# A change to a kernel

A Trainium2 kernel in Tile. Each change is traced through the code before it is run; then its result is given, and at the end why.

## The inputs

From the reference program:

~~~python
D_MODEL = 1024
BATCH = 1
SEQ = 512
DEPTH = 1
HEAD_DIM = 64
ROPE_THETA = 10000.0
NORM_EPS = 1e-6
NEG_INF = -1e30
DIFF_HEADS = 4
DIFF_V_DIM = 2 * HEAD_DIM
DIFF_WIDTH = DIFF_HEADS * DIFF_V_DIM
Q_BLOCK = 128
NSA_HEADS = 8
NSA_KV_GROUPS = 2
NSA_HEADS_PER_GROUP = NSA_HEADS // NSA_KV_GROUPS
NSA_WIDTH = NSA_HEADS * HEAD_DIM
KV_COLS = NSA_KV_GROUPS * HEAD_DIM
CMP_BLOCK = 32
CMP_STRIDE = 16
CMP_HIDDEN = 4 * HEAD_DIM
SLC_BLOCK = 64
SLC_TOPK = 16
WINDOW = 512
NSA_Q_BLOCK = 64
N_BRANCHES = 3
MIX_WIDTH = DIFF_WIDTH + NSA_WIDTH
IN_COLS = 2 * DIFF_HEADS * 2 * HEAD_DIM + DIFF_WIDTH + NSA_WIDTH + 6 * KV_COLS + NSA_HEADS * N_BRANCHES
D_FF = ((8 * D_MODEL + 3 * 256 - 1) // (3 * 256)) * 256
DEPTH_2 = 2
N_EVEN = (DEPTH_2 + 1) // 2
N_ODD = DEPTH_2 // 2
D_CONV_A = D_MODEL // 2
N_FOX_HEADS = (D_MODEL // 2) // HEAD_DIM
D_FOX = N_FOX_HEADS * HEAD_DIM
SHORT_CONV_WIDTH = 3
CONFORMER_CONV_WIDTH = 31
BLOCK_Q = 128
_FF_RAW = -(-8 * D_MODEL // 3)
OFF_GB = 0
def setup_inputs(seed=0):
    out = dict(first_inputs(seed))
    for name, value in second_inputs(seed + 1).items():
        if name != "x":
            out[name + "_2"] = value
    return out
def setup_inputs(seed=0):
    import zlib
    import numpy as np
    out = dict(_drawn_inputs(seed))
    spreads = {}
    factors = {'lambda_q2': 8.0,
     'k_cmp_pos': 8.0,
     'b_pw1_2': 5.798,
     'b_dw_2': 3.237,
     'ln_b_2': 6.635,
     'b_pw2_2': 3.814}
    for name, (base, spread) in spreads.items():
        noise = np.random.default_rng([zlib.crc32(name.encode()), seed]).standard_normal(out[name].shape)
        drawn = base * np.exp(spread * noise) if base else spread * noise
        out[name] = jnp.asarray(drawn.astype(out[name].dtype))
    for name, factor in factors.items():
        out[name] = (out[name] * factor).astype(out[name].dtype)
    return out
~~~

## The kernel

This version passes the check below. Parts that the changes do not touch are left out, as marked.

~~~python
from contextlib import ExitStack
from itertools import chain
import numpy as np
import concourse.bass as bass
import concourse.tile as tile
from concourse import mybir
from concourse._compat import with_exitstack
F32 = mybir.dt.float32
F32R = mybir.dt.float32r
BF16 = mybir.dt.bfloat16
AF = mybir.ActivationFunctionType
ALU = mybir.AluOpType
AX = mybir.AxisListType.X
MUL, ADD, SUB = ALU.mult, ALU.add, ALU.subtract
P = 128
S = 512
D = 1024
KC = D // P
DFF = 2816
NH = DFF // P
THIRDS = ((0, 8), (8, 8), (16, 6))
EPS = 1e-6
LN_EPS = 1e-5
NEG = -1e30
NC = 31
TAPS = 31
DQ, DK, DV, NQ, CK, CV, SK, SV, WK, WV, GT = (
    0, 512, 1024, 1536, 2048, 2176, 2304, 2432, 2560, 2688, 2816)
GB2, GC2, XA2, Q2, K2, V2, F2 = 0, 512, 1024, 1536, 2048, 2560, 3072
def _unit_list():
# ... lines 31 to 36 left out
    for l in range(3):
        u += [(n, l, j) for j in range(NH) for n in ("fg", "fu")]
        u += [("fd", l, t, m) for t in range(3) for m in range(KC)]
    u += [("in2", n, c) for n in ("q", "k", "gb", "gc", "xa") for c in range(4)]
    u += [("vf", i) for i in range(3)] + [("v2", i) for i in range(2)]
    u += [("wo2", k, m) for k in range(2) for m in range(4)]
    u += [("p1a", c) for c in range(8)] + [("p1g", c) for c in range(8)]
    u += [("p2", c) for c in range(8)]
    return {k: i for i, k in enumerate(u)}
UNITS = _unit_list()
COLS = {}
def _col(name, n):
    COLS[name] = (sum(w for _, w in COLS.values()), n)
# ... lines 50 to 52 left out
_col("b_pw1", 16)
_col("w_dw", 8 * TAPS)
_col("w_short", 12)
_col("subln", 1)
# ... lines 57 to 59 left out
NCOLS = sum(w for _, w in COLS.values())
CONST = {}
for _n, _w in (("causal", 128), ("tri", 128), ("bm", 4), ("rowok", 16), ("cmpmask", 512),
               ("cos", 512), ("sin", 512)):
    CONST[_n] = (sum(w for _, w in CONST.values()), _w)
NCONST = sum(w for _, w in CONST.values())
NPT1 = 1
L1_WANT = (0.5,) * 17 + (0.9,)
L2_WANT = (2.5,)
TURN = 1
KD = 15
NPE = (7,) * 5 + (16, 16, 12)
NPOOL = (11,) * 5 + (8, 8, 8)
NSUM = 6
NLATE = 5
CB = 9
NDIAG = max(NPE)
@with_exitstack
def kernel_body(ctx: ExitStack, tc: tile.TileContext, xT, cols_d, const_d, cw2_d, wts, outT):
    nc = tc.nc
    from concourse.masks import make_identity
    ctx.enter_context(tc.manual_schedule(engines={mybir.EngineType.PE}))
    constp = ctx.enter_context(tc.tile_pool(name="const", bufs=1))
    blkp = ctx.enter_context(tc.tile_pool(name="blk", bufs=12))
    rawp = ctx.enter_context(tc.tile_pool(name="raw", bufs=3))
    whp = ctx.enter_context(tc.tile_pool(name="wh", bufs=3))
    tmpp = ctx.enter_context(tc.tile_pool(name="tmp", bufs=7))
    smp = ctx.enter_context(tc.tile_pool(name="sm", bufs=8))
    statp = ctx.enter_context(tc.tile_pool(name="stat", bufs=2))
    accp = ctx.enter_context(tc.tile_pool(name="accp", bufs=1))
    dramp = ctx.enter_context(tc.tile_pool(name="dram", bufs=1, space=bass.MemoryType.DRAM))
    psum = ctx.enter_context(tc.tile_pool(name="psb", bufs=5, space=bass.MemoryType.PSUM))
    psum_s = ctx.enter_context(tc.tile_pool(name="pss", bufs=3, space=bass.MemoryType.PSUM))
    def blk(dt=F32):
        return blkp.tile([P, 4, S], dt, name="B", tag="B")
    def tmp(dt=F32):
        return tmpp.tile([P, S], dt, name="t", tag="t")
    def small(n=16):
        return smp.tile([P, n], F32, name="sm", tag="sm%d" % n)
    def bank(tag="b"):
        return psum.tile([P, S], F32, name=tag, tag="b")
    def sbank():
        return psum_s.tile([P, S], F32, name="s", tag="s")
    FULL = slice(0, S)
    HALF = (slice(0, S // 2), slice(S // 2, S))
    cols = constp.tile([P, NCOLS], F32, name="cols")
    gain0 = constp.tile([P, 8], F32, name="gain0")
    nc.sync.dma_start(out=gain0, in_=cols_d[:, 0:8])
    ident = constp.tile([P, P], F32, name="ident")
    make_identity(nc, ident)
    identb = constp.tile([P, P], BF16, name="identb")
    nc.gpsimd.tensor_copy(identb, ident)
    ones = constp.tile([P, P], F32, name="ones")
    nc.gpsimd.memset(ones, 1.0)
    mhalf = constp.tile([P, 4], F32, name="mhalf")
    nc.gpsimd.memset(mhalf, -0.5)
    maskn = constp.tile([P, P], BF16, name="maskn")
    maskp = constp.tile([P, P], BF16, name="maskp")
    tri = constp.tile([P, P], F32, name="tri")
    def col(name, i=0, n=1):
        o = COLS[name][0] + i
        return cols[:, o:o + n]
    wpools = [whp]
    wcount = [0]
    def wload(key, n=1024, lo=None, pool=None):
        raw = rawp.tile([P, 1024], F32, name="raw", tag="raw")
        nc.sync.dma_start(out=raw[:, :n], in_=wts[UNITS[key], :, :n])
        if pool is None:
            pool = wpools[wcount[0] % len(wpools)]
            wcount[0] += 1
        if pool is blkp:
            t = blk(F32R).rearrange("p c t -> p (c t)")
            hi, lw = t[:, 0:1024], t[:, 1024:2048]
        else:
            hi = pool.tile([P, 1024], F32R, name="whi", tag="whi")
            lw = pool.tile([P, 1024], F32R, name="wlo", tag="wlo")
        nc.scalar.activation(hi[:, :n], raw[:, :n], AF.Copy)
        (lo or nc.vector).tensor_tensor(lw[:, :n], raw[:, :n], hi[:, :n].bitcast(F32), op=SUB)
        return hi, lw
    def mm3(out, terms, start=True, stop=True):
        n = len(terms)
        for k, (ah, al, bh, bl) in enumerate(terms):
            nc.tensor.matmul(out, al, bh, start=start and k == 0, stop=False)
            nc.tensor.matmul(out, ah, bl, start=False, stop=False)
            nc.tensor.matmul(out, ah, bh, start=False, stop=stop and k == n - 1)
    class Act:
        def __init__(self, nch=8):
            self.h = [blk(F32R) for _ in range((nch + 3) // 4)]
            self.l = [blk(F32R) for _ in range((nch + 3) // 4)]
        def hi(self, c, ts=FULL):
            return self.h[c // 4][:, c % 4, ts]
        def lo(self, c, ts=FULL):
            return self.l[c // 4][:, c % 4, ts]
        def put(self, c, src, scale=None, ts=FULL):
            hi, lo = self.hi(c, ts), self.lo(c, ts)
            if scale is None:
                nc.scalar.activation(hi, src, AF.Copy)
                nc.vector.tensor_tensor(lo, src, hi.bitcast(F32), op=SUB)
            else:
                nc.scalar.activation(hi, src, AF.Copy, scale=scale)
                nc.vector.scalar_tensor_tensor(lo, src, scale, hi.bitcast(F32), op0=MUL, op1=SUB)
    def unit_mm(ps, w, act, k0, nk, woff=0, start=True, stop=True, ts=FULL):
        hi, lo = w
        mm3(ps, [(hi[:, woff + j * P:woff + (j + 1) * P], lo[:, woff + j * P:woff + (j + 1) * P],
                  act.hi(k0 + j, ts), act.lo(k0 + j, ts)) for j in range(nk)], start, stop)
    def unit_gen(ps, w, act, nk=KC, k0=0, woff=0, step=1, ts=FULL):
        for j in range(0, nk, step):
            n = min(step, nk - j)
            unit_mm(ps, w, act, k0 + j, n, woff + j * P, j == 0, j + n == nk, ts)
            yield 0.65 * n * (ts.stop - ts.start) / S
    def token_gen(ps, act, i, wv, step, n):
        for k in range(0, KC, 2):
            token_mm(ps, act, i, wv, step, n, (k, k + 1))
            yield 0.65 * n / 256
    def run(gen):
        for _ in gen:
            pass
    class Weave:
        def __init__(self, fill):
            self.fill = fill
            self.credit = 0.0
            self.over = False
        def want(self, t):
            self.credit += t
            while self.credit > 0 and not self.over:
                c = next(self.fill, None)
                if c is None:
                    self.over = True
                else:
                    self.credit -= c
        def until(self, cond):
            while not cond() and not self.over:
                c = next(self.fill, None)
                if c is None:
                    self.over = True
                else:
                    self.credit -= c
    class Start:
        def __init__(self, keys, pools):
            self.w = [wload(k, pool=p) for k, p in zip(keys, pools)]
            self.ps = None
        def step(self, act, k, ts):
            if self.ps is None:
                self.ps = [bank("mm") if n < 3 else sbank() for n in range(len(self.w))]
            for w, ps in zip(self.w, self.ps):
                o = slice(k * P, (k + 1) * P)
                mm3(ps[:, ts], [(w[0][:, o], w[1][:, o], act.hi(k, ts), act.lo(k, ts))], k == 0, k == KC - 1)
    class Stat:
        def __init__(self):
            self.acc = accp.tile([P, S], F32, name="acc", tag="acc")
            self.n = {}
            self.extra = [[], []]
        def add(self, src, ts=FULL, last=False):
            key = ts.start, ts.stop
            if last:
# ... lines 215 to 226 left out
            if ts == FULL:
                self.n["any"] = 1
    def colsum(srcs, tiles=range(4)):
        ps = sbank()
        for i in tiles:
            for k, s in enumerate(srcs):
                nc.tensor.matmul(ps[:, i:i + 1], s[:, i * P:(i + 1) * P], ones[:, 0:1],
                                 start=k == 0, stop=k == len(srcs) - 1)
        return ps
    def bcast(src, tiles=range(4)):
        ps = sbank()
        for i in tiles:
            nc.tensor.transpose(ps[:, i * P:(i + 1) * P], src[:, i:i + 1].to_broadcast([P, P]), ident)
        return ps
    class Rstd:
        def __init__(self, stat):
            self.stat = stat
            self.rc = statp.tile([P, 4], F32, name="rc", tag="rc")
            self.R = statp.tile([P, S], F32, name="R", tag="R")
        def one(self, h):
            t = slice(2 * h, 2 * h + 2)
            ps = colsum([self.stat.acc] + self.stat.extra[h], range(2 * h, 2 * h + 2))
            ms = small(4)
            nc.vector.tensor_scalar(ms[:, t], ps[:, t], 1.0 / D, EPS, op0=MUL, op1=ADD)
            nc.gpsimd.tensor_tensor(self.rc[:, t], ms[:, t], mhalf[:, t], op=ALU.pow)
        def two(self, h):
            pr = bcast(self.rc, range(2 * h, 2 * h + 2))
            nc.scalar.activation(self.R[:, HALF[h]], pr[:, HALF[h]], AF.Copy)
        def within(self, gen, n1, n2):
            n = 0
            for _ in gen:
                n += 1
                if n == n1:
                    self.one(0)
                    self.one(1)
                if n == n2:
                    self.two(0)
                    self.two(1)
# ... lines 265 to 270 left out
        def post(c, h):
            ts = HALF[h]
            x = xs[c // 4][:, c % 4, ts]
            t = tmp()
            nc.vector.scalar_tensor_tensor(t[:, ts], f[c // 4][:, c % 4, ts], col(gpost, c), rs.R[:, ts],
                                           op0=MUL, op1=MUL)
            (nc.gpsimd if c % 2 else nc.vector).tensor_tensor(x, x, t[:, ts], op=ADD)
            if gpre:
                act.put(c, x, scale=col(gpre, c), ts=ts)
                st.add(x, ts)
            else:
                nc.sync.dma_start(out=outT[c * P:(c + 1) * P, ts], in_=x)
        def go(c, h):
            if gpre:
                start.step(act, c, HALF[h])
# ... lines 286 to 314 left out
    def out_first(key, kh, act, f, lo=None):
        for mp in range(4):
            w = wload((key, kh, mp), lo=lo)
            for mi in range(2):
                m = mp * 2 + mi
                ps = bank("mm")
                yield from unit_gen(ps, w, act, 4, 0, mi * 512)
                nc.scalar.activation(f[m // 4][:, m % 4, :], ps, AF.Copy)
    def out_second(key, kh, act, f, xs, gpost, gpre, start_keys, start_pools, pre_keys, last=iter(())):
        fst = Stat()
        tail = []
# ... lines 326 to 334 left out
        def add(ps, m, ts):
            fm = f[m // 4][:, m % 4, ts]
            nc.vector.tensor_tensor(fm, ps[:, ts], fm, op=ADD)
            fst.add(fm, ts, last=m == 7)
# ... lines 339 to 343 left out
                def unit(ts, m=mp * 2 + mi, mi=mi, w=w):
                    ps = bank("mm")
                    yield from unit_gen(ps[:, ts], w, act, 4, 0, mi * 512, ts=ts)
                    add(ps, m, ts)
                tail.append(lambda h, unit=unit: unit(HALF[h]))
        return transition(tail, fst, f, xs, gpost, gpre, start_keys, start_pools, pre_keys)
    dscr = dramp.tile([8, 2, P, NDIAG * P], F32, name="dscr")
    def diag_jobs(pool):
        wsp = pool.tile([P, 2, 8 * TAPS], F32R, name="wsp")
# ... lines 353 to 366 left out
    def ffn(l, xs, start, act, st, gpost, gpre, start_keys, start_pools, pre_keys=None, extra=None):
        rs = Rstd(st)
        R = rs.R
        wys = ExitStack()
        wyp = wys.enter_context(tc.tile_pool(name="wy", bufs=1))
# ... lines 372 to 375 left out
        def pair(j):
            res = []
            for n in ("fg", "fu"):
                w = pre.pop((n, l, j), None) or wload((n, l, j))
                ps = bank("mm")
                yield from unit_gen(ps, w, act, step=2)
                res.append(ps)
            pairs[j] = res
# ... lines 384 to 410 left out
                def down(ts, m=m, w=w, hid=hid, nj=nj, t=t):
                    ps = bank("mm")
                    yield from unit_gen(ps[:, ts], w, hid, nj, ts=ts)
                    fm = f[m // 4][:, m % 4, ts]
                    if t == 0:
                        nc.scalar.activation(fm, ps[:, ts], AF.Copy)
                    else:
                        nc.vector.tensor_tensor(fm, ps[:, ts], fm, op=ADD)
                    if t == 2:
                        fst.add(fm, ts, last=m == 7)
# ... lines 421 to 427 left out
    class PT:
        def __init__(self, pool, i):
            self.h = pool.tile([P, 1408], F32R, name="pth%d" % i)
            self.l = pool.tile([P, 1408], F32R, name="ptl%d" % i)
            for t in (self.h, self.l):
                nc.gpsimd.memset(t[:, 0:P].bitcast(F32), 0.0)
        AV = ((0, 640, 512, 0), (1, 256, 384, 128), (2, 1152, 256, 256), (3, 0, 256, 256))
        def fill(self, p):
            def piece(parts, off):
                ps = bank("pt")
                for n, (i, kb) in enumerate(parts):
                    nc.tensor.transpose(ps[:, n * P:(n + 1) * P], p[i][:, kb * P:(kb + 1) * P], ident)
                n = len(parts) * P
                nc.scalar.activation(self.h[:, off:off + n], ps[:, :n], AF.Copy)
                nc.vector.tensor_tensor(self.l[:, off:off + n], ps[:, :n], self.h[:, off:off + n].bitcast(F32), op=SUB)
            piece([(i, 0) for i in range(4)], 640)
            piece([(3, 3), (1, 1), (2, 1), (3, 1)], P)
            piece([(2, 2), (3, 2)], 1152)
        def av(self, out, passes, start, stop):
            n = 0
            for kb, off, w, q0 in self.AV:
                for lhs, which in passes:
                    rhs = (self.h if which == "h" else self.l)[:, off:off + w]
                    nc.tensor.matmul(out[:, q0:], lhs(kb), rhs, start=start and n == 0,
                                     stop=stop and n == 4 * len(passes) - 1)
                    n += 1
    def scores(q, k1, k2, i, mask):
        n = (i + 1) * P
        w = max(256, n)
        ps = sbank()
        ql = q[:, i * P:(i + 1) * P]
        nc.tensor.matmul(ps[:, :w], ql, k1[:, :w], start=True, stop=False)
        nc.tensor.matmul(ps[:, :w], ql, k2[:, :w], start=False, stop=False)
        nc.tensor.matmul(ps[:, i * P:n], identb, mask, start=False, stop=True)
        return ps, n
    def rows(ppool):
        p = ppool.tile([P, 1280], F32, name="p", tag="p")
        return [p[:, o:o + n] for o, n in ((0, 128), (128, 256), (384, 384), (768, 512))]
    def softmax_rows(ppool, q, k1, k2):
        nm, sm = small(4), small(4)
        ps_ = rows(ppool)
        for i in range(4):
            s, n = scores(q, k1, k2, i, maskn)
            nc.vector.tensor_reduce(nm[:, i:i + 1], s[:, :n], axis=AX, op=ALU.max, negate=True)
            nc.scalar.activation(ps_[i], s[:, :n], AF.Exp, bias=nm[:, i:i + 1], accum_out=sm[:, i:i + 1])
        return ps_, sm
    def fold_halves(av, dst):
        t = tmp()
        nc.scalar.activation(t[0:64], av[64:128], AF.Copy)
        nc.vector.tensor_tensor(dst, av[0:64], t[0:64], op=ADD)
    def token_mm(ps, act, i, wv, step, n, ks=range(KC)):
        mm3(ps, [(act.hi(k)[:, i * P:(i + 1) * P], act.lo(k)[:, i * P:(i + 1) * P],
                  wv[k // step][0][:, (k % step) * n:(k % step) * n + n],
                  wv[k // step][1][:, (k % step) * n:(k % step) * n + n]) for k in ks],
            ks[0] == 0, ks[-1] == KC - 1)
    def pipeline(units, fil, want, hooks={}):
# ... lines 484 to 501 left out
        return tail
    def adv(gen, n=1):
        for _ in range(n):
            next(gen, None)
    with ExitStack() as es:
        l1 = es.enter_context(tc.tile_pool(name="l1", bufs=1))
        xs0 = [blk() for i in range(2)]
        cR = l1.tile([P, S], F32, name="cR")
        sR = l1.tile([P, S], F32, name="sR")
        con = blk().rearrange("p c t -> p (c t)")[:, 0:788]
        bm = l1.tile([P, 4], F32, name="bm")
        rowok = l1.tile([P, 16], F32, name="rowok")
        cmpb = l1.tile([P, S], BF16, name="cmpb")
        def xload(c):
            nc.sync.dma_start(out=xs0[c // 4][:, c % 4, :], in_=xT[c * P:(c + 1) * P, :])
# ... lines 517 to 539 left out
        rc, R = rs.rc, rs.R
        nc.vector.tensor_tensor(cR, cR, R, op=MUL)
        nc.vector.tensor_tensor(sR, sR, R, op=MUL)
        def cst(name):
            o, n = CONST[name]
            return con[:, o:o + n]
# ... lines 546 to 551 left out
        def proj(key, lo=None):
            w = wload(key, lo=lo)
            ps = bank("mm")
            unit_mm(ps, w, act, 0, KC)
            return ps
        def rope_gen(name, q, lo=None):
            ws = [wload(("in1", name + n), lo=lo) for n in "AB"]
            ps = []
            for w in ws:
                ps.append(bank("mm"))
                yield from unit_gen(ps[-1], w, act)
            scr[name] = rope_pair(name, q, ps)
        scr = {}
        def rope_pair(name, q, AB):
            A, B = AB
# ... lines 567 to 577 left out
            d = dramp.tile([4, P, S], F32, name="scr_" + name)
# ... lines 579 to 581 left out
        def load_rows(d, order):
            t = blk(F32R)
            for n, i in enumerate(order):
                nc.sync.dma_start(out=t[32 * n:32 * n + 32].bitcast(F32),
                                  in_=d[i].rearrange("(m r) t -> r m t", m=4))
            return t
        def load_q(d):
            return load_rows(d, (0, 1, 2, 3))
        def load_k(d):
            return load_rows(d, (0, 1, 2, 3)), load_rows(d, (2, 3, 0, 1))
        VC = [l1.tile([P, 4, P], F32R, name="vc%d" % g) for g in range(2)]
        PC = [[l1.tile([P, S], F32R, name="pc%d%d" % (g, i)) for i in range(2)] for g in range(2)]
        gates = l1.tile([P, 4, 24], F32, name="gates")
        nlam = l1.tile([P, 1], F32, name="nlam")
        sub8 = l1.tile([P, 1], F32, name="sub8")
        ptp = es.enter_context(tc.tile_pool(name="pt1", bufs=1))
        pp = es.enter_context(tc.tile_pool(name="p1", bufs=2))
        PTs = [PT(ptp, i) for i in range(NPT1)]
        npt = [0]
        def next_pt():
            npt[0] += 1
            return PTs[npt[0] % len(PTs)]
        KA, KB = load_k(rope_pair("ks", False, start.ps[0:2]))
        Q = [load_q(rope_pair("nq0", True, pq))]
        VV = blk(F32R)
# ... lines 607 to 617 left out
        nc.scalar.activation(z, z, AF.Exp, scale=-1.0)
# ... lines 619 to 621 left out
        cp = cpp.enter_context(tc.tile_pool(name="cmp", bufs=1))
# ... lines 623 to 643 left out
        cw2 = cp.tile([P, 2, 2, 64], F32, name="cw2")
# ... lines 645 to 659 left out
        def compress(s):
# ... lines 661 to 668 left out
            for w4 in range(4):
                raw = rawp.tile([P, 1024], F32, name="raw", tag="raw")
# ... lines 671 to 687 left out
            hT = cp.tile([P, 2, 62], F32, name="hT%d" % s)
# ... lines 689 to 709 left out
            else:
                for g in range(2):
                    rep = cp.tile([P, 2, P], F32, name="rep%d" % g)
# ... lines 713 to 719 left out
                    vt = cp.tile([P, P], F32R, name="vt%d" % g)
# ... lines 721 to 762 left out
        def dv_gen(c):
            if not dvt:
                dvt.extend((blk(F32R), blkx.tile([P, 4, S], F32R, name="dvl")))
            wv = [wload(("dv", c, i), lo=gp) for i in range(2)]
            for i in range(4):
                ps = bank("mm")
                yield from token_gen(ps[:, 0:256], act, i, wv, 4, 256)
                dh = dvt[0][:, i, c * 256:(c + 1) * 256]
                nc.scalar.activation(dh, ps[:, 0:256], AF.Copy, scale=rc[:, i:i + 1])
                nc.vector.scalar_tensor_tensor(dvt[1][:, i, c * 256:(c + 1) * 256], ps[:, 0:256], rc[:, i:i + 1],
                                               dh.bitcast(F32), op0=MUL, op1=SUB)
# ... lines 774 to 798 left out
        blkx = es.enter_context(tc.tile_pool(name="blkx", bufs=1))
# ... lines 800 to 805 left out
            def __init__(self, g, hh, src):
                self.g, self.hh, self.src = g, hh, src
# ... lines 808 to 823 left out
            def turn(self):
                self.pt = next_pt()
                self.pt.fill(self.p)
# ... lines 827 to 844 left out
        def load_d(i):
            qk[i] = (load_q(scr["dq%d" % i]),) + load_k(scr["dk%d" % i])
        class DiffUnit:
            def __init__(self, hd):
                self.hd = hd
# ... lines 850 to 870 left out
            def turn(self):
                self.pt = next_pt()
                self.pt.fill(self.p)
# ... lines 874 to 897 left out
        def out_gen():
            f1.extend(blk() for _ in range(2))
            yield from out_first("wo1", 1, mixn, f1, lo=gp)
# ... lines 901 to 904 left out
        def load_first():
            fills[0].want(100)
            load_d(0)
        last = pipeline(units, lambda k: fills[0 if k < KD else 1 if k < 17 else 2], L1_WANT,
                 {KD: load_first, 17: lambda: load_d(1)})
        for _ in range(2):
# ... lines 911 to 914 left out
    wxp = ctx.enter_context(tc.tile_pool(name="wx", bufs=3))
    starts = (wxp, wxp, wxp, whp)
    wpools.append(wxp)
    def reload_x(src):
        xs = [blk() for _ in range(2)]
        for i in range(2):
            nc.sync.dma_start(out=xs[i], in_=src[i * 512:(i + 1) * 512, :].rearrange("(c p) t -> p c t", p=P))
        return xs
    def ffn_keys(l):
        return [(n, l, j) for j in range(2) for n in ("fg", "fu")]
    def ffn_pre(l):
        return [((n, l, 2), 1024) for n in ("fg", "fu")]
    xs = reload_x(xT)
    start, act, st = out_second("wo1", 0, mixd, f, xs, "attn_post", "ffn_pre", ffn_keys(0), starts, ffn_pre(0), last)
    with tc.tile_pool(name="wsp", bufs=1) as wsp:
# ... lines 930 to 932 left out
    with ExitStack() as es:
        xd = dramp.tile([D, S], F32, name="xd")
        for i in range(2):
            nc.sync.dma_start(out=xd[i * 512:(i + 1) * 512, :].rearrange("(c p) t -> p c t", p=P), in_=xs[i])
        l2 = es.enter_context(tc.tile_pool(name="l2", bufs=1))
        ptp = es.enter_context(tc.tile_pool(name="pt2", bufs=1))
        pp = es.enter_context(tc.tile_pool(name="p2", bufs=2))
        rs = Rstd(st)
        rc, R = rs.rc, rs.R
        def proj2(key, lo=None):
            w = wload(key, lo=lo)
            ps = bank("mm")
            yield from unit_gen(ps, w, act)
            return ps
        fl = l2.tile([P, 4, 8], F32, name="fl")
        def v_gen(wv, n, step):
            V = blk(F32R)
# ... lines 950 to 962 left out
        def split2(c, ps, sc, dsts):
            t = tmp()
            nc.vector.tensor_tensor(t, ps, R, op=MUL)
            H, L = tmp(F32R), tmp(F32R)
            nc.scalar.activation(H, t, AF.Copy, scale=sc)
            nc.vector.scalar_tensor_tensor(L, t, sc, H.bitcast(F32), op0=MUL, op1=SUB)
            for a in range(2):
                r = slice(64 * a, 64 * a + 64)
                for dst, (u, v) in zip(dsts, ((H, L), (L, H))):
                    nc.sync.dma_start(out=dst[0:64, 2 * (c % 2) + a, :].bitcast(F32), in_=u[r].bitcast(F32))
                    nc.sync.dma_start(out=dst[64:128, 2 * (c % 2) + a, :].bitcast(F32), in_=v[r].bitcast(F32))
        QF, KF = [blk(F32R)], [(blk(F32R), blk(F32R))]
        vg = v_gen([pre.pop(("vf", i), None) or wload(("vf", i), n, pool=whp) for i, n in enumerate((792, 792, 528))],
                   264, 3)
        def pieces():
            for k, t in enumerate(vg):
                yield t
                if k == 7:
                    for c in range(2):
                        split2(c, start.ps[2 * c], -0.125, QF)
                        split2(c, start.ps[2 * c + 1], 1.0, KF[0])
# ... lines 984 to 988 left out
        nc.scalar.activation(az, az, AF.Exp, scale=-1.0)
        nc.scalar.activation(az, az, AF.Ln, bias=ones[:, 0:1])
        nc.vector.tensor_scalar(mz, fz, 0.0, None, op0=ALU.min)
        lf = l2.tile([P, 32], F32, name="lf")
# ... lines 993 to 997 left out
        def qk_more(c):
            if c == 2:
                QF.append(blk(F32R))
                KF.append((blk(F32R), blk(F32R)))
            ps = yield from proj2(("in2", "q", c), gp)
            split2(c, ps, -0.125, [QF[1]])
            ps = yield from proj2(("in2", "k", c), gp)
            split2(c, ps, 1.0, KF[1])
        mixa = []
        def conv_chunk(c):
            up = l2.tile([P, S + 2], F32, name="up")
# ... lines 1009 to 1027 left out
        def filler2():
            for c in (2, 3):
                yield from qk_more(c)
            wv = [wload(("v2", i), pool=whp, lo=gp) for i in range(2)]
            yield from v_gen(wv, 256, 4)
            for c in range(4):
                yield from conv_chunk(c)
        class FoxUnit:
            def __init__(self, h):
                self.h = h
# ... lines 1038 to 1057 left out
            def turn(self):
                self.pt = PTs[0]
                self.pt.fill(self.p)
# ... lines 1061 to 1075 left out
        def out2():
            f.extend(blk() for _ in range(2))
            yield from out_first("wo2", 0, mixa[0], f)
        fil = Weave(chain(filler2(), out2()))
        fil.want(7.8)
        pc = bank("mm")
        for i in range(4):
            for j in range(i + 1):
                nc.tensor.matmul(pc[:, 8 * i:8 * i + 8], tri if j == i else ones, lf[:, 8 * j:8 * j + 8],
                                 start=j == 0, stop=j == i)
        cc = l2.tile([P, 4, 8], F32, name="cc")
        ncc = l2.tile([P, 4, 8], F32, name="ncc")
        nc.vector.tensor_copy(cc, pc[:, 0:32].rearrange("p (i h) -> p i h", i=4))
        nc.vector.tensor_scalar(ncc, pc[:, 0:32].rearrange("p (i h) -> p i h", i=4), -1.0, None, op0=MUL)
        fil.want(2.6)
        pipeline([FoxUnit(h) for h in range(8)], lambda u: fil, L2_WANT, {4: lambda: fil.until(lambda: len(Vf) == 2)})
        fil.want(1000)
    xs = reload_x(xd)
# ... lines 1094 to 1097 left out
    with ExitStack() as es:
        l3 = es.enter_context(tc.tile_pool(name="l3", bufs=1))
        gtp = es.enter_context(tc.tile_pool(name="gt", bufs=3))
        ytp = es.enter_context(tc.tile_pool(name="yt", bufs=3))
        sqp = es.enter_context(tc.tile_pool(name="sq", bufs=2))
        rs = Rstd(st)
        R = rs.R
        cv = [blk() for _ in range(2)]
        PAD = TAPS - 1
        mu = l3.tile([P, S], F32, name="mu")
        rstd = l3.tile([P, S], F32, name="rstd")
        nshift = l3.tile([P, S], F32R, name="nshift")
        identr = l3.tile([P, P], F32R, name="identr")
        nc.scalar.activation(identr, ident, AF.Copy)
        s1 = l3.tile([P, S], F32, name="s1")
        s2 = rstd
        pairs = {c: start.ps[2 * c:2 * c + 2] for c in range(2)}
        def pair(c):
            res = []
            for n in ("p1a", "p1g"):
                w = pre.pop((n, c), None) or wload((n, c))
                ps = bank("mm")
                yield from unit_gen(ps, w, act, step=2)
                res.append(ps)
            pairs[c] = res
        gated = {}
        def gate(c):
            pa, pg = pairs.pop(c)
            up = ups[:, c % 3 * 544:c % 3 * 544 + PAD + S]
            u2 = blk(F32R).rearrange("p c t -> p (c t)")
            uh, ul = u2[:, 0:PAD + S], u2[:, 544:544 + PAD + S]
            nc.gpsimd.memset(up[:, 0:PAD], 0.0)
            zg, ta = [gtp.tile([P, S], F32, name="g", tag="g") for _ in range(2)]
            nc.vector.tensor_tensor(zg, pg, R, op=MUL)
            nc.scalar.activation(zg, zg, AF.Sigmoid, bias=col("b_pw1", 8 + c))
            nc.vector.tensor_tensor(ta, pa, R, op=MUL)
            yield
            nc.vector.scalar_tensor_tensor(up[:, PAD:], ta, col("b_pw1", c), zg, op0=ADD, op1=MUL)
            nc.scalar.activation(uh, up, AF.Copy)
            yield
            nc.vector.tensor_tensor(ul, up, uh.bitcast(F32), op=SUB)
            gated[c] = up, uh, ul
        def diag_load(c):
            res = []
            for q in range(0, NPE[c], 8):
                n = min(8, NPE[c] - q)
                pool = wpools[wcount[0] % len(wpools)] if c < 5 else whp
                wcount[0] += 1
                d2 = [pool.tile([P, 1024], F32R, name="d" + t, tag=t) for t in ("whi", "wlo")]
                for i in range(2):
                    nc.sync.dma_start(out=d2[i][:, :n * P].bitcast(F32), in_=dscr[c, i, :, q * P:(q + n) * P])
                res += [(k, d2[0][:, (k - q) * P:(k - q + 1) * P], d2[1][:, (k - q) * P:(k - q + 1) * P])
                        for k in range(q, q + n)]
            return res
        def pe_taps(c, pcv, diag, uh, ul, ts=FULL, part=slice(None)):
            last = diag[part][-1][0] == NPE[c] - 1
            t0, t1 = ts.start, ts.stop
            mm3(pcv[:, ts], [(dh, dl, uh[:, k + t0:k + t1], ul[:, k + t0:k + t1]) for k, dh, dl in diag[part]],
                diag[part][0][0] == 0, last and c < 2)
            if last and c >= 2:
                nc.tensor.matmul(pcv[:, ts], identr, nshift[:, ts], start=False, stop=True)
        def long_conv(c, pcv, up, ts=FULL):
            tap = lambda k: col("w_dw", c * TAPS + k)
            x = lambda k: up[:, k + ts.start:k + ts.stop]
            k1 = NPE[c]
            k0 = k1 + NPOOL[c]
            y2 = ytp.tile([P, S], F32, name="y", tag="y")[:, ts]
            nc.scalar.activation(y2, x(k1), AF.Identity, scale=tap(k1), bias=col("b_dw", c))
            for k in range(k1 + 1, k0):
                t = tmp()[:, ts]
                nc.scalar.activation(t, x(k), AF.Copy, scale=tap(k))
                nc.gpsimd.tensor_tensor(y2, y2, t, op=ADD)
            yield
            y = cv[c // 4][:, c % 4, ts]
            z = scr[:, c % 2, ts]
            late = c == 0 or c >= NLATE
            for n, k in enumerate(range(k0, TAPS)):
                o = y if n % 2 else z
                if n == 0 or n == 1 and late:
                    nc.vector.tensor_scalar(o, x(k), tap(k), None, op0=MUL)
                else:
                    nc.vector.scalar_tensor_tensor(o, x(k), tap(k), pcv[:, ts] if n == 1 else o, op0=MUL, op1=ADD)
                yield
            nc.vector.tensor_tensor(y, y, z, op=ADD)
            yield
            if late:
                nc.vector.tensor_tensor(y, y, pcv[:, ts], op=ADD)
                yield
            nc.vector.tensor_tensor(y, y, y2, op=ADD)
        def sums(c, d):
            if c == 0:
                nc.scalar.activation(s2, d, AF.Square)
                nc.gpsimd.tensor_copy(s1, d)
                return
            t = sqp.tile([P, S], F32, name="q", tag="q")
            nc.scalar.activation(t, d, AF.Square)
            if c < NSUM:
                nc.gpsimd.tensor_tensor(s1, s1, d, op=ADD)
                nc.gpsimd.tensor_tensor(s2, s2, t, op=ADD)
                if c == NSUM - 1:
                    pend.append((s1, s2))
            else:
                pend.append((d, t))
        pend = []
        scr = blk()
        ups = blk().rearrange("p c t -> p (c t)")
        rs.within(pair(2), 2, 4)
        es.enter_context(tc.manual_schedule(engines={mybir.EngineType.DVE}))
        for n in ("p1a", "p1g"):
            pre[n, 3] = wload((n, 3))
        run(gate(0))
        ds = [cv[c // 4][:, c % 4, :] for c in range(KC)]
        for c in range(KC - 1):
            nxt = gate(c + 1)
            up, uh, ul = gated[c]
            pcv = sbank()
            pe_taps(c, pcv, diag_load(c), uh, ul)
            conv = long_conv(c, pcv, up)
            adv(conv, 3)
            adv(nxt)
            adv(conv, 2)
            if c + 4 < KC:
                pre["p1a", c + 4] = wload(("p1a", c + 4))
            elif c == 5:
                start = Start([("p2", m) for m in range(2)], starts)
            elif c == 6:
                start.w.append(wload(("p2", 2), pool=wxp))
            adv(nxt)
            adv(conv, 2)
            if c + 4 < KC:
                pre["p1g", c + 4] = wload(("p1g", c + 4))
            elif c == 6:
                start.w.append(wload(("p2", 3), pool=whp))
            adv(nxt)
            if c == 1:
                pm = bank("mm")
                nc.tensor.matmul(pm, ones, ds[0], start=True, stop=True)
                nc.scalar.activation(nshift, pm, AF.Copy, scale=-1.0 / P)
            if c in (1, 2):
                nc.vector.tensor_tensor(ds[c - 1], ds[c - 1], nshift.bitcast(F32), op=ADD)
            if c:
                sums(c - 1, ds[c - 1])
            if c + 3 < KC:
                run(pair(c + 3))
            run(conv)
        c = KC - 1
        up, uh, ul = gated[c]
        pcv = sbank()
        diag = diag_load(c)
        sums(c - 1, ds[c - 1])
        first, late = pend[:1], pend[1:]
        psd = [bank("mm") for _ in range(2)]
        for h, ts in enumerate(HALF):
            nc.tensor.matmul(psd[h][:, ts], ones, first[0][0][:, ts], start=True, stop=False)
        early = small(8)
        pa = colsum([first[0][0]])
        nc.vector.tensor_scalar(early[:, 0:4], pa[:, 0:4], 1.0 / D, None, op0=MUL)
        pb = colsum([first[0][1]])
        nc.vector.tensor_scalar(early[:, 4:8], pb[:, 0:4], 1.0 / D, LN_EPS, op0=MUL, op1=ADD)
        q = sqp.tile([P, S], F32, name="q", tag="q")
        late.append((ds[c], q))
        m1, ms, rc = small(4), small(4), small(4)
        def square(h):
            nc.scalar.activation(q[:, HALF[h]], ds[KC - 1][:, HALF[h]], AF.Square)
        def stats(h):
            ts, t = HALF[h], slice(2 * h, 2 * h + 2)
            e = slice(4 + 2 * h, 6 + 2 * h)
            tiles = range(2 * h, 2 * h + 2)
            pa = colsum([d for d, _ in late], tiles)
            for k, (d, _) in enumerate(late):
                nc.tensor.matmul(psd[h][:, ts], ones, d[:, ts], start=False, stop=k == len(late) - 1)
            pb = colsum([t for _, t in late], tiles)
            nc.scalar.activation(mu[:, ts], psd[h][:, ts], AF.Copy, scale=1.0 / D)
            yield
            nc.vector.scalar_tensor_tensor(m1[:, t], pa[:, t], 1.0 / D, early[:, t], op0=MUL, op1=ADD)
            nc.vector.tensor_tensor(m1[:, t], m1[:, t], m1[:, t], op=MUL)
            nc.vector.tensor_tensor(m1[:, t], early[:, e], m1[:, t], op=SUB)
            nc.vector.scalar_tensor_tensor(ms[:, t], pb[:, t], 1.0 / D, m1[:, t], op0=MUL, op1=ADD)
            nc.gpsimd.tensor_tensor(rc[:, t], ms[:, t], mhalf[:, t], op=ALU.pow)
            yield
            pr = bcast(rc, tiles)
            nc.scalar.activation(rstd[:, ts], pr[:, ts], AF.Copy)
        pe_taps(c, pcv, diag, uh, ul, HALF[0])
        pe_taps(c, pcv, diag, uh, ul, HALF[1])
        run(long_conv(c, pcv, up, HALF[0]))
        square(0)
        nc.scalar.activation(ytp.tile([P, S], F32, name="y", tag="y")[:, 0:4], mhalf, AF.Silu)
        st0, st1 = stats(0), stats(1)
        conv = long_conv(c, pcv, up, HALF[1])
        adv(st0)
        adv(conv, CB)
        adv(st0)
        run(conv)
        run(st0)
        vact = Act()
        items = [(c, ts) for ts in HALF for c in range(KC)]
        n = len(items)
        def part(i):
            return ds[items[i][0]][:, items[i][1]]
        def centre(i):
            if i < n:
                nc.vector.tensor_tensor(part(i), part(i), mu[:, items[i][1]], op=SUB)
        def scale(i):
            if i < n:
                nc.vector.tensor_tensor(part(i), part(i), rstd[:, items[i][1]], op=MUL)
        def silu(i):
            if i < n:
                c = items[i][0]
                nc.scalar.activation(part(i), part(i), AF.Silu, scale=col("ln_g", c), bias=col("ln_b", c))
        with tc.manual_schedule(engines={mybir.EngineType.Activation}):
            for i in range(2):
                centre(i)
                scale(i)
            silu(0)
            square(1)
            for i, (c, ts) in enumerate(items):
                nc.scalar.activation(vact.hi(c, ts), part(i), AF.Copy)
                centre(i + 2)
                scale(i + 2)
                silu(i + 1)
                nc.vector.tensor_tensor(vact.lo(c, ts), part(i), vact.hi(c, ts).bitcast(F32), op=SUB)
                start.step(vact, c, ts)
                if i in (2, 4, 5):
                    adv(st1)
        f = [blk() for _ in range(2)]
        fst = Stat()
        tail = []
        for m in range(KC):
            w = None if m < 4 else wload(("p2", m), pool=whp if m > 4 else None)
            def pw2(ts, m=m, w=w):
                if m < 4:
                    ps = start.ps[m]
                else:
                    ps = bank("mm")
                    yield from unit_gen(ps[:, ts], w, vact, ts=ts)
                fm = f[m // 4][:, m % 4, ts]
                nc.scalar.activation(fm, ps[:, ts], AF.Identity, bias=col("b_pw2", m))
                fst.add(fm, ts, last=m == 7)
            if m < 5:
                run(pw2(FULL))
            else:
                tail.append(lambda h, pw2=pw2: pw2(HALF[h]))
    start, act, st = transition(tail, fst, f, xs, "mix_post1", "ffn_pre1", ffn_keys(2), starts, ffn_pre(2))
    ffn(2, xs, start, act, st, "ffn_post1", None, None, None)
def _chunk(W, k0, nk, cols):
    w = W[k0 * P:(k0 + nk) * P][:, cols]
    return w.reshape(nk, P, -1).transpose(1, 0, 2).reshape(P, -1)
def _pack_weights(a):
    out = np.zeros((len(UNITS), P, 1024), np.float32)
    def put(key, w):
        out[UNITS[key], :, :w.shape[1]] = w
    def halves(bases, which):
        return np.concatenate([np.arange(b + 32 * which, b + 32 * which + 32) for b in bases])
    W = a["w_in"][0]
# ... lines 1352 to 1362 left out
    c = np.concatenate([np.arange(SV, SV + 128), np.arange(WV, WV + 128), np.arange(GT, GT + 24)])
    for i, (k, n) in enumerate(((0, 3), (3, 3), (6, 2))):
        put(("vg", i), _chunk(W, k, n, c))
    for cc in range(2):
        for i in range(2):
            put(("dv", cc, i), _chunk(W, 4 * i, 4, np.arange(DV + 256 * cc, DV + 256 * cc + 256)))
    for s, n in enumerate(("k_cmp_w1", "v_cmp_w1")):
        w1 = a[n][0].reshape(16, P, 256)
        for i in range(4):
# ... lines 1372 to 1378 left out
    for l in range(2):
        w = a["w_ffn_in_2"][l]
        ffs.append((w[:, :DFF], w[:, DFF:], a["w_ffn_out_2"][l]))
    ar = lambda j: slice(j * P, (j + 1) * P)
    for l, (wg, wu, wd) in enumerate(ffs):
        for j in range(NH):
            put(("fg", l, j), _chunk(wg, 0, 8, ar(j)))
            put(("fu", l, j), _chunk(wu, 0, 8, ar(j)))
        for t, (j0, nj) in enumerate(THIRDS):
            for m in range(KC):
                put(("fd", l, t, m), _chunk(wd, j0, nj, ar(m)))
    W = a["w_in_2"][0]
    for n, b in (("q", Q2), ("k", K2), ("gb", GB2), ("gc", GC2), ("xa", XA2)):
        for c in range(4):
            put(("in2", n, c), _chunk(W, 0, 8, slice(b + c * P, b + (c + 1) * P)))
    c = np.concatenate([np.arange(V2, V2 + 256), np.arange(F2, F2 + 8)])
    for i, (k, n) in enumerate(((0, 3), (3, 3), (6, 2))):
        put(("vf", i), _chunk(W, k, n, c))
    for i in range(2):
        put(("v2", i), _chunk(W, 4 * i, 4, np.arange(V2 + 256, V2 + 512)))
    W = a["w_pw1_2"][0]
# ... lines 1400 to 1406 left out
    def put(name, w):
        o, n = COLS[name]
        out[:, o:o + n] = w
# ... lines 1410 to 1427 left out
def _constants():
    out = np.zeros((P, NCONST), np.float32)
    def put(name, w):
        o, n = CONST[name]
        out[:, o:o + n] = w
# ... lines 1433 to 1443 left out
    put("cos", np.tile(np.cos(ang), (4, 1)))
    put("sin", np.tile(np.sin(ang), (4, 1)))
    return out
def kernel(**inputs):
# ... lines 1448 to 1459 left out
    args = [nc.dram_tensor(n, v.shape, mybir.dt.from_np(v.dtype), kind="ExternalInput").ap() for n, v in arrays.items()]
    out = nc.dram_tensor("out_0_dram", (D, S), F32, kind="ExternalOutput").ap()
# ... lines 1462 to 1466 left out
~~~

## The check

Each version is built for the chip and then run in the instruction-level simulator with its race detector on. The run must end, and the outputs must be finite and agree with the reference within bounds. A version can fail by a data race, a semaphore race, a deadlock, NaN or inf, wrong values, a read of memory that it has not written, or a refusal by the build. The simulator fills memory that was never written with NaN and refuses most reads of bytes that still belong to an earlier tile. Tile gives a tile its slot at its first write; tiles of one tag take their slots in the order in which the code first writes them, while other ready work may be reordered; a deadlock over slots is found when the kernel is built.

## Change 1, to the kernel above

~~~diff
--- before.py
+++ after.py
@@ -68,11 +68,15 @@
 L2_WANT = (2.5,)
 TURN = 1
 KD = 15
-NPE = (7,) * 5 + (16, 16, 12)
+NPE = (7,) * 5 + (16, 16, 20)
 NPOOL = (11,) * 5 + (8, 8, 8)
 NSUM = 6
 NLATE = 5
-CB = 9
+LPE = (12, 20)
+LPOOL = (8, 6)
+LCUT = (8, 14)
+LPOS = (4, 2)
+LST = (3, 4, 5, 5)
 NDIAG = max(NPE)
 @with_exitstack
 def kernel_body(ctx: ExitStack, tc: tile.TileContext, xT, cols_d, const_d, cw2_d, wts, outT):
@@ -1149,18 +1153,17 @@
                 res += [(k, d2[0][:, (k - q) * P:(k - q + 1) * P], d2[1][:, (k - q) * P:(k - q + 1) * P])
                         for k in range(q, q + n)]
             return res
-        def pe_taps(c, pcv, diag, uh, ul, ts=FULL, part=slice(None)):
-            last = diag[part][-1][0] == NPE[c] - 1
+        def pe_taps(c, pcv, diag, uh, ul, ts=FULL, last=True):
             t0, t1 = ts.start, ts.stop
-            mm3(pcv[:, ts], [(dh, dl, uh[:, k + t0:k + t1], ul[:, k + t0:k + t1]) for k, dh, dl in diag[part]],
-                diag[part][0][0] == 0, last and c < 2)
+            mm3(pcv[:, ts], [(dh, dl, uh[:, k + t0:k + t1], ul[:, k + t0:k + t1]) for k, dh, dl in diag],
+                diag[0][0] == 0, last and c < 2)
             if last and c >= 2:
                 nc.tensor.matmul(pcv[:, ts], identr, nshift[:, ts], start=False, stop=True)
-        def long_conv(c, pcv, up, ts=FULL):
+        def long_conv(c, pcv, up, ts=FULL, k1=None, npool=None):
             tap = lambda k: col("w_dw", c * TAPS + k)
             x = lambda k: up[:, k + ts.start:k + ts.stop]
-            k1 = NPE[c]
-            k0 = k1 + NPOOL[c]
+            k1 = k1 or NPE[c]
+            k0 = k1 + (npool or NPOOL[c])
             y2 = ytp.tile([P, S], F32, name="y", tag="y")[:, ts]
             nc.scalar.activation(y2, x(k1), AF.Identity, scale=tap(k1), bias=col("b_dw", c))
             for k in range(k1 + 1, k0):
@@ -1245,50 +1248,53 @@
         pcv = sbank()
         diag = diag_load(c)
         sums(c - 1, ds[c - 1])
-        first, late = pend[:1], pend[1:]
-        psd = [bank("mm") for _ in range(2)]
-        for h, ts in enumerate(HALF):
-            nc.tensor.matmul(psd[h][:, ts], ones, first[0][0][:, ts], start=True, stop=False)
-        early = small(8)
-        pa = colsum([first[0][0]])
-        nc.vector.tensor_scalar(early[:, 0:4], pa[:, 0:4], 1.0 / D, None, op0=MUL)
-        pb = colsum([first[0][1]])
-        nc.vector.tensor_scalar(early[:, 4:8], pb[:, 0:4], 1.0 / D, LN_EPS, op0=MUL, op1=ADD)
+        pcv2 = bank("mm")
+        early, m1, m2, ms, rc = small(8), small(4), small(4), small(4), small(4)
         q = sqp.tile([P, S], F32, name="q", tag="q")
-        late.append((ds[c], q))
-        m1, ms, rc = small(4), small(4), small(4)
+        def early_sums():
+            pa = colsum([d for d, _ in pend])
+            nc.vector.tensor_scalar(early[:, 0:4], pa[:, 0:4], 1.0 / D, None, op0=MUL)
+            pb = colsum([t for _, t in pend])
+            nc.vector.tensor_scalar(early[:, 4:8], pb[:, 0:4], 1.0 / D, LN_EPS, op0=MUL, op1=ADD)
         def square(h):
             nc.scalar.activation(q[:, HALF[h]], ds[KC - 1][:, HALF[h]], AF.Square)
         def stats(h):
             ts, t = HALF[h], slice(2 * h, 2 * h + 2)
             e = slice(4 + 2 * h, 6 + 2 * h)
             tiles = range(2 * h, 2 * h + 2)
-            pa = colsum([d for d, _ in late], tiles)
-            for k, (d, _) in enumerate(late):
-                nc.tensor.matmul(psd[h][:, ts], ones, d[:, ts], start=False, stop=k == len(late) - 1)
-            pb = colsum([t for _, t in late], tiles)
-            nc.scalar.activation(mu[:, ts], psd[h][:, ts], AF.Copy, scale=1.0 / D)
+            pa = colsum([ds[KC - 1]], tiles)
+            pb = colsum([q], tiles)
             yield
             nc.vector.scalar_tensor_tensor(m1[:, t], pa[:, t], 1.0 / D, early[:, t], op0=MUL, op1=ADD)
-            nc.vector.tensor_tensor(m1[:, t], m1[:, t], m1[:, t], op=MUL)
-            nc.vector.tensor_tensor(m1[:, t], early[:, e], m1[:, t], op=SUB)
-            nc.vector.scalar_tensor_tensor(ms[:, t], pb[:, t], 1.0 / D, m1[:, t], op0=MUL, op1=ADD)
+            nc.vector.tensor_tensor(m2[:, t], m1[:, t], m1[:, t], op=MUL)
+            nc.vector.tensor_tensor(m2[:, t], early[:, e], m2[:, t], op=SUB)
+            nc.vector.scalar_tensor_tensor(ms[:, t], pb[:, t], 1.0 / D, m2[:, t], op0=MUL, op1=ADD)
             nc.gpsimd.tensor_tensor(rc[:, t], ms[:, t], mhalf[:, t], op=ALU.pow)
+            yield
+            pm = bcast(m1, tiles)
+            nc.scalar.activation(mu[:, ts], pm[:, ts], AF.Copy)
             yield
             pr = bcast(rc, tiles)
             nc.scalar.activation(rstd[:, ts], pr[:, ts], AF.Copy)
-        pe_taps(c, pcv, diag, uh, ul, HALF[0])
-        pe_taps(c, pcv, diag, uh, ul, HALF[1])
-        run(long_conv(c, pcv, up, HALF[0]))
+        pe_taps(c, pcv, diag[:LPE[0]], uh, ul, HALF[0])
+        diag = diag[:LPE[1]]
+        conv = long_conv(c, pcv, up, HALF[0], LPE[0], LPOOL[0])
+        adv(conv, LPOS[0])
+        early_sums()
+        run(conv)
+        pe_taps(c, pcv2, diag[:LCUT[0]], uh, ul, HALF[1], False)
         square(0)
         nc.scalar.activation(ytp.tile([P, S], F32, name="y", tag="y")[:, 0:4], mhalf, AF.Silu)
         st0, st1 = stats(0), stats(1)
-        conv = long_conv(c, pcv, up, HALF[1])
+        conv = long_conv(c, pcv2, up, HALF[1], LPE[1], LPOOL[1])
         adv(st0)
-        adv(conv, CB)
+        pe_taps(c, pcv2, diag[LCUT[0]:LCUT[1]], uh, ul, HALF[1], False)
+        nb = TAPS - LPE[1] - LPOOL[1] + 2
+        adv(conv, nb)
         adv(st0)
-        run(conv)
+        adv(st0)
         run(st0)
+        pe_taps(c, pcv2, diag[LCUT[1]:], uh, ul, HALF[1])
         vact = Act()
         items = [(c, ts) for ts in HALF for c in range(KC)]
         n = len(items)
@@ -1309,7 +1315,6 @@
                 centre(i)
                 scale(i)
             silu(0)
-            square(1)
             for i, (c, ts) in enumerate(items):
                 nc.scalar.activation(vact.hi(c, ts), part(i), AF.Copy)
                 centre(i + 2)
@@ -1317,8 +1322,10 @@
                 silu(i + 1)
                 nc.vector.tensor_tensor(vact.lo(c, ts), part(i), vact.hi(c, ts).bitcast(F32), op=SUB)
                 start.step(vact, c, ts)
-                if i in (2, 4, 5):
-                    adv(st1)
+                if i == LPOS[1]:
+                    run(conv)
+                    square(1)
+                adv(st1, LST.count(i))
         f = [blk() for _ in range(2)]
         fst = Stat()
         tail = []
~~~

### Trace

1. Inventory, in diff order.
   - Constants: `NPE[7]` goes 12→20, so `NDIAG` goes 16→20 and the DRAM tile `dscr` becomes [8,2,128,2560]. `CB` goes; `LPE`, `LPOOL`, `LCUT`, `LPOS`, `LST` are new.
   - `pe_taps`: takes a list and a `last` flag in place of `part`.
   - `long_conv`: optional `k1`, `npool`.
   - Last chunk: the two `psd` banks go; `pcv2` (tag "b") and `m2` (tag "sm4") are new; `early_sums` and `stats` are rewritten; chunk 7's second half is cut into three PE parts.
   - Final loop: `run(conv)`, `square(1)` and the steps of `st1` move in.

2. Weight slots. `diag_load(7)` now runs q=0, 8, 16 with n=8, 8, 4, so three pairs come from `whp` (3 slots per tag). `start.w.append(wload(("p2", 3), pool=whp))` at c=6 already holds one slot until the last `start.step`. Does the third pair wait for ever?
   - First writes in order: diag 6 in two slots, p2-3 in the third, then diag 7 pieces d0 and d1 in the slots diag 6 leaves. d2 needs another.
   - d0 (taps 0–7) is read by `diag[:LPE[0]]` on HALF[0] and by `diag[:LCUT[0]]` = taps 0–7 on HALF[1]. After that second call d0 is free.
   - The next PE call reads taps 8–13, all in d1. d2 (taps 16–19) is first read by `diag[LCUT[1]:]`, which starts at 14.
   - PE is in code order, and d0's last reader stands before d2's first reader and needs nothing from d2. No cycle.

3. `wcount` advances by one more, so the pool of p2-4 (`whp if m > 4 else None`) flips. If it falls on `whp`, p2-4 to p2-7 want four slots, but m=4 is consumed by `run(pw2(FULL))` before the tail, so its slot frees. If it falls on `wxp`, it waits for p2-0..2, whose last reader is the final `start.step`, earlier on PE. The two `ffn_pre(2)` loads still take two slots of `whp`. Nothing hangs in the printed lines; `transition` is partly left out.

4. Who writes dscr's taps 12–19 of chunk 7? `diag_jobs` is partly left out. The printed line gives `wsp` 8 * TAPS columns, which cover every tap, and chunks 5 and 6 already use 16. Whether its loop follows `NPE[c]` is not shown, so this remains a residual risk.

5. Tap coverage, HALF[0]. PE does 0–11. `long_conv` with k1=12, npool=8 does 12–19 through ScalarE and GpSimd, then `range(20, 31)` on VectorE. That is 31 taps once each. `last=True` with c=7 adds the `nshift` matmul with stop.
   - HALF[1]: PE does 0–7, 8–13 and 14–19; GpSimd 20–25; VectorE 26–30. Also 31, each once.
   - Flags: `diag[0][0] == 0` is true only for the first piece; the others continue with start False. The first two have `last=False`, so `nshift` enters once.
   - Only `pcv2[:, HALF[1]]` is written and read, and no other group opens in that bank. The Trainium skill's PSUM page says a first_mm clears the bank's bits in the quadrants written, and here it comes once, before the other pieces.

6. Does the conv generator read `pcv2` before the third PE piece is coded? HALF[1] yields: one after the pool taps, five for taps 26–30, one after `y, y, z`: 7. `nb` = 31−20−6+2 = 7, so `adv(conv, nb)` stops just before `nc.vector.tensor_tensor(y, y, pcv[:, ts], op=ADD)`. `late` holds since c=7 ≥ 5, so no earlier tap takes `pcv`. `diag[LCUT[1]:]` comes next, and `run(conv)` at i=2 does the add. Program order is right, so Tile sees a read after the write.

7. Statistics. `pend` after `sums(6)` is [(s1, s2), (ds6, t6)]. `early` holds mean and mean square plus `LN_EPS` of chunks 0–6; `stats` adds chunk 7 from `ds[KC - 1]` and `q`.
   - `m1` = mean; `m2` = m1²; then early − m2; `ms` adds pb/D. The result is variance plus eps.
   - `m1` is no longer overwritten, and `bcast(m1, tiles)` spreads the mean to `mu`, replacing the full-width sum by `ones`. The transpose of a broadcast column puts src[p, i] in column p of every row, as it does for `rc`.
   - `s2 = rstd` is an alias: is it overwritten early? `early_sums` reads all four tiles of s2 before `st0` writes `rstd[:, ts]`. Closed by that order.
   - Each VectorE op has at most one PSUM tensor (`pa` or `pb`), and GpSimd touches only SBUF.

8. Generator counts. `st0`: three `adv` and a `run` pass the three yields and finish with `rstd`. `st1`: `LST.count(i)` gives one step at 3, one at 4 and two at 5, four in all, so the body ends at i=5.
   - `centre(i + 2)` first meets HALF[1] at i=6 (item 8), after i=5 wrote `mu` and `rstd` for that half.
   - `square(1)` at i=2 follows `run(conv)`, and `st1`'s sums start at i=3. Good.

9. Could the in-order engines cross-block? VectorE at i=2: lo(2), add of `pcv2`, add of `y2`. `pcv2`'s last matmul precedes every `start.step`, so PE does not wait on the loop for it. ScalarE order: Copy(2), silu(3), square(1); silu(3) needs scale(3), issued at i=1. PE at i=3: step 3, then colsums that need square(1). VectorE at i=4 needs those sums, behind lo(4), which needs Copy(4) and hence silu(4), coded at i=3 after scale(4) at i=2. At i=5, PE transposes `m1` from i=4, then `rc` from GpSimd. Each wait points back.
   - The earlier VectorE point: `adv(conv, 4)` then `early_sums`; its colsums stand on PE after `diag[:12]`, which only needs d0 and d1. Closes.

10. PSUM slots. Tag "b" (5): `pcv2` plus three `start.ps` banks is 4. Tag "s" (3): `pcv`, early pa and pb make 3; `pcv` is last read by the HALF[0] add before `st0` needs its second tile. In the loop `start.ps[3]` stays, `st1` pa and pb fill the other two, and pm, pr follow once the i=4 VectorE ops read them. No shortage.

11. SBUF slots. "sm4": m1, m2, ms, rc of 8. "y" (3): h0's y2, the dummy Silu tile, h1's y2; the last reuses chunk 6's slot, already read. "q" (2): `q` takes t5's slot after GpSimd added t5 to s2. `scr`'s last read is y+z, and `uh`, `ul` are last read on PE before the loop; `vact`'s blocks find free slots, since `act` is last read in `pair(7)`.

12. Weighing. The `pcv2` split, alias and counts all close. What remains is the unseen part of `diag_jobs` with 20 taps. The forecast is a pass.

Verdict before the run: it passes the check (chance of passing: 80 in 100).

### Result

The version passed the check.

## Why change 1 passed

A near version read memory that it had not written, or went out of bounds:

~~~text
RuntimeError: Attempt to read data for sbuf tensor mu_11651 (id: 1405) accessed memory that's potentially conflicting with
  - whi_11119 (line 138, id: 1342)
~~~

From that version to this one:

~~~diff
--- before.py
+++ after.py
@@ -77,5 +77,5 @@
 LCUT = (8, 14)
 LPOS = (4, 2)
-LST = (4, 5, 6, 6)
+LST = (3, 4, 5, 5)
 NDIAG = max(NPE)
 @with_exitstack
~~~

The most fragile place is the read of `mu[:, items[i][1]]` by `centre(i + 2)`. `items` holds eight parts of the first half, so at i=6 that call reaches item 8, the first that reads columns 256 to 511 of `mu`. In the loop `centre` and `scale` stand before `adv(st1, LST.count(i))`, so `st1` must have written that half by the end of i=5.

`stats` has four pieces: sums, VectorE and `pow` work, the `mu` copy, the `rstd` copy. With `LST = (3, 4, 5, 5)` the third and fourth run at i=5, one trip early enough. With `(4, 5, 6, 6)` they run at i=6, after `centre(8)` and `scale(8)` are coded. `mu`'s second half then has no writer before its first reader, and Tile cannot order a read behind a write coded later.

The message fits: the read of `mu_11651` met bytes that still belong to `whi_11119`. It does not name the reading instruction; `centre(8)` is the likely one. The deciding rule comes from the stated check and the message: bytes must be written under the tile's own name first. In the kernel before the change, `if i in (2, 4, 5): adv(st1)` protected it: `mu` was copied in the first piece, at i=2. What the near version would return on a chip was not run.

The trace in hindsight. The forecast was right. Step 8 decided it: it counted four pieces of `st1`, placed the last two at i=5, and set that against `centre(i + 2)` first meeting the second half at i=6. That is the very margin the near version loses.

One clause of step 1 is false: the steps of `st1` did not move into the final loop, since `if i in (2, 4, 5):` already ran them there; only `run(conv)` and `square(1)` moved in, and the trips of `st1` changed. No later step rests on that clause.

The pass settles the doubt of step 4 in the simulator: taps 12 to 19 of chunk 7 in `dscr` reach the check with right values, though the loop of `diag_jobs` is not printed. It also shows that the third weight pair of step 2 finds its slot. Step 3 on the `ffn_pre(2)` loads rested on the left-out `transition`, step 11's slots for `vact` on unprinted block lifetimes.

To carry over. When a generator's steps are spread over a software-pipelined loop that reads ahead, find the first trip whose look-ahead reads each new part of its output, and check that the writing step is coded in an earlier trip or above the read.
